# A change to a kernel

A Trainium2 kernel in Tile. Each change is traced through the code before it is run; then its result is given, and at the end why.

## The inputs

From the reference program:

~~~python
D_MODEL = 2048
BATCH = 1
SEQ = 256
DEPTH = 2
N_A_LAYERS = DEPTH // 2
N_B_LAYERS = DEPTH - N_A_LAYERS
EPS = 1e-6
SSM_EXPAND = 2
D_INNER = SSM_EXPAND * D_MODEL
SSM_HEAD_DIM = 64
SSM_HEADS = D_INNER // SSM_HEAD_DIM
SSM_GROUPS = 8
SSM_HEADS_PER_GROUP = SSM_HEADS // SSM_GROUPS
D_STATE = 128
CONV_WIDTH = 4
SSD_CHUNK = 128
D_BC = SSM_GROUPS * D_STATE
D_XBC = D_INNER + 2 * D_BC
D_IN_PROJ = D_INNER + D_XBC + SSM_HEADS
ATT_HEAD_DIM = 128
ATT_HEADS = D_MODEL // ATT_HEAD_DIM
D_ATT = ATT_HEADS * ATT_HEAD_DIM
Q_BLOCK = 128
FFN_MULT_OF = 256
D_FF = -(-8 * D_MODEL // (3 * FFN_MULT_OF)) * FFN_MULT_OF
kernel_name = 'yoco_mamba2_fox_hybrid'
_drawn_inputs = setup_inputs
def setup_inputs(seed: int = 0) -> dict:
    key = jax.random.key(seed)
    ks = jax.random.split(key, 24)
    f32 = jnp.float32
    def nrm(k, shape, scale):
        return jax.random.normal(k, shape, f32) * scale
    def gain(k, shape):
        return 1.0 + 0.02 * jax.random.normal(k, shape, f32)
    x = nrm(ks[0], (BATCH, SEQ, D_MODEL), 1.0)
    a_norm_w = gain(ks[1], (N_A_LAYERS, D_MODEL))
    a_in_proj = nrm(ks[2], (N_A_LAYERS, D_MODEL, D_IN_PROJ), D_MODEL ** -0.5)
    a_conv_w = nrm(ks[3], (N_A_LAYERS, CONV_WIDTH, D_XBC), CONV_WIDTH ** -0.5)
    a_conv_b = nrm(ks[4], (N_A_LAYERS, D_XBC), 0.02)
    dt0 = jnp.exp(jax.random.uniform(ks[5], (N_A_LAYERS, SSM_HEADS), f32, math.log(1e-3), math.log(1e-1)))
    a_dt_bias = dt0 + jnp.log(-jnp.expm1(-dt0))
    a_A_log = jnp.log(jax.random.uniform(ks[6], (N_A_LAYERS, SSM_HEADS), f32, 1.0, 16.0))
    a_D = 1.0 + 0.1 * jax.random.normal(ks[7], (N_A_LAYERS, SSM_HEADS), f32)
    a_gnorm_w = gain(ks[8], (N_A_LAYERS, D_INNER))
    a_out_proj = nrm(ks[9], (N_A_LAYERS, D_INNER, D_MODEL), D_INNER ** -0.5)
    kv_norm_w = gain(ks[10], (D_MODEL,))
    w_kvf = nrm(ks[11], (D_MODEL, 2 * D_ATT + ATT_HEADS), D_MODEL ** -0.5)
    b_f = jax.random.uniform(ks[12], (ATT_HEADS,), f32, 1.0, 4.0)
    k_norm_w = gain(ks[13], (ATT_HEAD_DIM,))
    b_norm_w = gain(ks[14], (N_B_LAYERS, D_MODEL))
    w_q = nrm(ks[15], (N_B_LAYERS, D_MODEL, D_ATT), D_MODEL ** -0.5)
    q_norm_w = gain(ks[16], (N_B_LAYERS, ATT_HEAD_DIM))
    w_o = nrm(ks[17], (N_B_LAYERS, D_ATT, D_MODEL), D_ATT ** -0.5)
    ffn_norm_w = gain(ks[18], (DEPTH, D_MODEL))
    w_gate_up = nrm(ks[19], (DEPTH, D_MODEL, 2 * D_FF), D_MODEL ** -0.5)
    w_down = nrm(ks[20], (DEPTH, D_FF, D_MODEL), D_FF ** -0.5)
    return {'x': x, 'a_norm_w': a_norm_w, 'a_in_proj': a_in_proj, 'a_conv_w': a_conv_w,
            'a_conv_b': a_conv_b, 'a_dt_bias': a_dt_bias, 'a_A_log': a_A_log, 'a_D': a_D,
            'a_gnorm_w': a_gnorm_w, 'a_out_proj': a_out_proj, 'kv_norm_w': kv_norm_w,
            'w_kvf': w_kvf, 'b_f': b_f, 'k_norm_w': k_norm_w, 'b_norm_w': b_norm_w,
            'w_q': w_q, 'q_norm_w': q_norm_w, 'w_o': w_o, 'ffn_norm_w': ffn_norm_w,
            'w_gate_up': w_gate_up, 'w_down': w_down}
def setup_inputs(seed=0):
    import zlib
    import numpy as np
    out = dict(_drawn_inputs(seed))
    spreads = {}
    factors = {'a_gnorm_w': 3.396,
     'kv_norm_w': 8.0,
     'k_norm_w': 8.0,
     'b_norm_w': 8.0,
     'q_norm_w': 8.0,
     'ffn_norm_w': 3.52}
    for name, (base, spread) in spreads.items():
        noise = np.random.default_rng([zlib.crc32(name.encode()), seed]).standard_normal(out[name].shape)
        drawn = base * np.exp(spread * noise) if base else spread * noise
        out[name] = jnp.asarray(drawn.astype(out[name].dtype))
    for name, factor in factors.items():
        out[name] = (out[name] * factor).astype(out[name].dtype)
    return out
~~~

## The kernel

This version passes the check below. Parts that the changes do not touch are left out, as marked.

~~~python
from collections import deque
from contextlib import ExitStack
import concourse.bass as bass
import concourse.tile as tile
from concourse import mybir
from concourse.masks import make_identity, make_upper_triangular
from concourse._compat import with_exitstack
F32 = mybir.dt.float32
F32R = mybir.dt.float32r
AF = mybir.ActivationFunctionType
ALU = mybir.AluOpType
AX = mybir.AxisListType
PSUM = bass.MemoryType.PSUM
DRAM = bass.MemoryType.DRAM
P = 128
T = 256
NT = T // P
DM = 2048
KD = DM // P
NB = 512
DI = 4096
G = 8
NH = 64
HPG = NH // G
HD = 64
DFF = 5632
NFB = DFF // NB
AH = 16
EPS = 1e-6
SCALE = 128.0 ** -0.5
BIG = 1e30
KT = 4
WOUT, DN0, DN1 = (4, 6), (3, 7), (3, 6, 9)
WARM = 9
RAW = 6
SPL = 4
PACE = 8
LAT = 0.4
STEP = 1.3
AHEAD = (4.0, 4.0, 4.0)
C_AN, C_F0, C_KV, C_BN, C_F1 = 0, 16, 32, 48, 64
C_GN = 80
C_QW, C_KW = 112, 113
C_CW = 114
NCOLS = C_CW + 48 * 5
R_DTB, R_AL, R_D, R_BF = 0, 64, 128, 192
NROWS = 208
class Do(tuple):
    def __add__(self, other):
        return Do(tuple(self) + tuple(other))
def E(us):
    return Do((("E", us, None),))
def V(us):
    return Do((("V", us, None),))
def A(us, table=None):
    return Do((("A", us, table),))
def Q(us):
    return Do((("Q", us, None),))
EXP, SILU = "exp", "silu"
SYNC = object()
EVAC = object()
class Task:
    def __init__(self, gen, queue, ready=0.0):
        self.gen, self.queue, self.ready = gen, queue, ready
        self.done, self.evac, self.sync, self.on, self.last = False, False, False, None, "E"
class Flow:
    def __init__(self):
        self.urgent, self.mid, self.lazy = deque(), deque(), deque()
        self.at = {"E": 0.0, "A": 0.0, "V": 0.0, "Q": 0.0}
        self.table, self.current = None, None
    def spawn(self, gen, queue=None):
        q = self.urgent if queue is None else queue
        t = Task(gen, q, max(self.at["E"], self.current.ready if self.current else 0.0))
        q.append(t)
        return t
    def work(self, eng, us, ready=0.0, table=None):
        if table is not None and table != self.table:
            self.table = table
            us += 1.3
        self.at[eng] = max(self.at[eng], ready) + us
        return self.at[eng]
    def advance(self, t):
        outer, self.current = self.current, t
        t.sync = False
        try:
            v = next(t.gen)
            if isinstance(v, Task):
                t.on = v
            elif v is SYNC:
                t.sync = True
            elif v is EVAC:
                t.evac = True
            else:
                for eng, us, table in v:
# ... lines 95 to 99 left out
    def waits(self, t):
        if t.on is not None and t.on.done:
            t.ready = max(t.ready, t.on.ready)
            t.on = None
        return t.on is not None
    def pump(self):
        for q, ahead in ((self.urgent, AHEAD[0]), (self.mid, AHEAD[1]), (self.lazy, AHEAD[2])):
            while q:
                t = q[0]
                now = self.at["E"]
                if t.done:
                    q.popleft()
                elif self.waits(t) or t.ready > now + (-LAT if t.sync else ahead):
                    break
                elif max(self.at["A"], self.at["V"]) > now + ahead:
                    return
                else:
                    self.advance(t)
    def finish_all(self, lazy=True):
        for q in (self.urgent, self.mid, self.lazy) if lazy else (self.urgent, self.mid):
            while q:
                self.finish(q[-1])
                q.popleft()
    def finish(self, t, evac=False):
        while not (t.evac if evac else t.done):
            first = t.queue[0]
            if first.done:
                t.queue.popleft()
            elif self.waits(first):
                self.finish(first.on)
            else:
                self.advance(first)
class Slot:
    def __init__(self, summed=False):
        self.tile, self.task, self.summed, self.sums, self.adder = None, None, summed, None, None
class Unit:
    def __init__(self, blk, kg, src, width, ks, step=2):
        self.blk, self.kg, self.src, self.width, self.ks = blk, kg, src, width, ks
        self.pieces = [list(range(a, min(a + step, len(ks)))) for a in range(0, len(ks), step)]
        self.raw, self.dead = None, False
class Sum:
    def __init__(self, one, other):
        self.one, self.other, self.tile, self.made = one, other, None, False
class Block:
    def __init__(self, xs, done, fills=None, wcol=None):
        self.xs, self.done, self.fills, self.wcol = xs, done, fills, wcol
        self.units, self.ps, self.task, self.after = [], None, None, None
class Cross:
    def __init__(self, left, right, parts, made):
        self.left, self.right, self.parts, self.made, self.ps = left, right, parts, made, {}
        self.order = "fdcaegb" if made else "dgacebf"
class Group:
    def __init__(self, cross, units, x, first, last):
        self.cross, self.units, self.x, self.first, self.last = cross, units, x, first, last
@with_exitstack
def kernel_body(ctx: ExitStack, tc: tile.TileContext, xT_d, x_d, cols_d, rows_d, wdt_d, win_d,
# ... lines 156 to 158 left out
    const = ctx.enter_context(tc.tile_pool(name="const", bufs=1))
    slots = ctx.enter_context(tc.tile_pool(name="slots", bufs=15))
    wraw = ctx.enter_context(tc.tile_pool(name="wraw", bufs=RAW))
    wspl = ctx.enter_context(tc.tile_pool(name="wspl", bufs=SPL))
    work = ctx.enter_context(tc.tile_pool(name="work", bufs=4))
    phase = ctx.enter_context(tc.tile_pool(name="phase", bufs=1))
    small = ctx.enter_context(tc.tile_pool(name="small", bufs=4))
    acc = ctx.enter_context(tc.tile_pool(name="acc", bufs=4, space=PSUM))
    mis = ctx.enter_context(tc.tile_pool(name="mis", bufs=4, space=PSUM))
    dram = ctx.enter_context(tc.tile_pool(name="dram", bufs=1, space=DRAM))
    uid = [0]
    def nm(s):
        uid[0] += 1
        return f"{s}_{uid[0]}"
    def slot(shape, dtype=F32, name="sl"):
        return slots.tile(shape, dtype, tag="slot", name=nm(name))
    def bank(shape):
        return mis.tile(shape, F32, tag="mis", name=nm("mis"))
    def tok(name):
        return work.tile([P, NB], F32, tag="tok", name=nm(name))
    def tiny(width, name):
        return small.tile([P, width], F32, tag=f"{name}{width}", name=nm(name))
    flow = Flow()
    spawn = flow.spawn
    def split_hi(hi, src, scal=None):
        if scal is None:
            nc.scalar.copy(out=hi, in_=src)
        else:
            nc.scalar.activation(hi, src, AF.Copy, scale=scal)
    def split_lo(hi, lo, src, scal=None):
        if scal is None:
            nc.vector.tensor_tensor(out=lo, in0=src, in1=hi.bitcast(F32), op=ALU.subtract)
        else:
            nc.vector.scalar_tensor_tensor(out=lo, in0=src, scalar=scal, in1=hi.bitcast(F32),
                                           op0=ALU.mult, op1=ALU.subtract)
    def split(hi, lo, src, scal=None):
        split_hi(hi, src, scal)
        split_lo(hi, lo, src, scal)
    cols = const.tile([P, NCOLS], F32, name="cols")
    rows = const.tile([P, NROWS], F32, name="rows")
    nc.sync.dma_start(out=cols, in_=cols_d)
    table = const.tile([P, 8], F32, name="table")
    nc.vector.memset(table, 0.0)
    nc.scalar.copy(out=table, in_=table)
    ident = const.tile([P, P], F32, name="ident")
    make_identity(nc, ident)
    triu = const.tile([P, P], F32, name="triu")
    make_upper_triangular(nc, triu)
    ones = const.tile([P, P], F32, name="ones")
    nc.gpsimd.memset(ones, 1.0)
    mhalf = const.tile([P, 4], F32, name="mhalf")
    nc.gpsimd.memset(mhalf, -0.5)
    amask = const.tile([P, 2, P], F32, name="amask")
    nc.gpsimd.memset(amask, 0.0)
    nc.gpsimd.affine_select(out=amask[:, 1, :], in_=amask[:, 1, :], compare_op=ALU.is_ge, fill=-BIG,
                            base=0, pattern=[[-1, P]], channel_multiplier=1)
    h = const.tile([P, NT, DM], F32, name="h")
    def col(i):
        return cols[:, i:i + 1]
    blocks = []
    sums = []
    def halves(b, kg, src, ks):
        w = src.rearrange("p (k n) -> p k n", n=NB)
        return [Unit(b, kg, w[:, 2 * i:2 * i + 2], NB, ks[i]) for i in range(2)]
    def wide(xs, src, done, fills=None, wcol=None):
        b = Block(xs, done, fills, wcol)
        for kg in range(len(xs)):
            b.units += halves(b, kg, src[kg], ([0, 1], [2, 3]))
        blocks.append(b)
    def narrow(xs, src, width, done, wcol=None):
        b = Block(xs, done, None, wcol)
        b.units.append(Unit(b, 0, src, width, list(range(KT * len(xs))), NB // width))
        blocks.append(b)
    def pair(xs, sources, done, fills, crossed, parts, made=False):
        both = [Block(xs, d, f) for d, f in zip(done, fills)]
        x = Cross(*both, parts, made)
        order, rights = [], []
        for kg in range(len(xs)):
            us = [halves(b, kg, src[kg], ([0, 2], [1, 3])) for b, src in zip(both, sources)]
            if kg in crossed:
                if not (made and kg > crossed[0]):
                    order += rights
                    rights = []
                (b11, b21), (b12, b22) = us
                if made:
                    c, a = Sum(b22.src, b12.src), Sum(b22.src, b21.src)
                    sums.extend((c, a))
                    first = {"f": b12, "d": b21, "c": Unit(None, kg, c, NB, [1, 3]),
                             "a": Unit(None, kg, a, NB, [1, 3]), "g": b11}
                else:
                    first = {"d": b21, "g": b11, "+": b22, "f": b12}
                order.append(Group(x, first, xs[kg], kg == crossed[0], kg == crossed[-1]))
            else:
                for b, u in zip(both, us):
                    b.units += u
                order += us[0]
                rights += us[1]
        if made and len(crossed) > 1:
            n = next(i for i in range(len(order) - 1, 0, -1) if isinstance(order[i], Group))
            both[0].after = order.pop(n)
            order.append(both[0].after)
        blocks.append(order + rights)
    def next_sum(n=1):
        for _ in range(n):
            i = next((i for i, v in enumerate(sums) if not v.made), None)
            if i is None:
                return
            for v in sums[i:i + 2]:
                if v.tile is None:
                    v.tile = dram.tile([P, 2, NB], F32, name=nm("wsum"))
                    nc.gpsimd.dma_start(out=v.tile, in_=v.one)
            nc.gpsimd.dma_start(out=sums[i].tile, in_=sums[i].other, accum_op=ALU.add)
            sums[i].made = True
    def slot_of(s):
        t = None
        while t is not s.task:
            t = s.task
            flow.finish(t)
        return s.tile
    def load(u, apart=False, before=None):
        u.raw = wraw.tile([P, len(u.ks), u.width], F32, tag="wraw", name=nm("wraw"))
        src = u.src
        if isinstance(src, Sum):
            while not src.made:
                next_sum()
            src = src.tile
        for js in u.pieces if apart else [range(len(u.ks))]:
            if before is not None:
                before([u.ks[j] for j in js])
            nc.sync.dma_start(out=u.raw[:, js[0]:js[-1] + 1, :], in_=src[:, js[0]:js[-1] + 1, :])
    def split_piece(u, js):
        n = len(js)
        us = n * u.width / 1024
        ready = flow.work("V", 1.14 * us, flow.work("A", 0.95 * us, flow.at["E"]) + LAT)
        raw = u.raw[:, js[0]:js[0] + n, :]
        wcol = u.blk.wcol
        u.dead = js is u.pieces[-1]
        if u.width < NB:
            both = wspl.tile([P, n, 2, u.width], F32R, tag="whi", name=nm("whi"))
            if wcol is not None:
                nc.vector.tensor_tensor(out=raw, in0=raw, op=ALU.mult,
                                        in1=cols[:, wcol + js[0]:wcol + js[0] + n].unsqueeze(2).to_broadcast([P, n, u.width]))
            split(both[:, :, 0, :], both[:, :, 1, :], raw)
            return both, None, ready
        hi = wspl.tile([P, n, u.width], F32R, tag="whi", name=nm("whi"))
        lo = wspl.tile([P, n, u.width], F32R, tag="wlo", name=nm("wlo"))
        if wcol is None:
            split(hi, lo, raw)
        else:
            for i, j in enumerate(js):
                split(hi[:, i, :], lo[:, i, :], raw[:, i, :], col(wcol + u.kg * KT + u.ks[j]))
        return hi, lo, ready
    def split_cross(group, name):
        us = group.units
        def add(out, in0, in1):
            flow.work("V", 1.22, flow.at["E"])
            nc.vector.tensor_tensor(out=us[out].raw, in0=us[in0].raw, in1=us[in1].raw, op=ALU.add)
        if group.cross.made:
            place, dead = {"e": "c", "b": "c"}, {"f": "f", "c": "d", "a": "a", "g": "g", "b": "c"}
            early, late = {}, {"c": ("c", "c", "d"), "e": ("c", "c", "g")}
        else:
            place, dead = {"a": "d", "c": "+", "e": "d", "b": "+"}, {"c": "g", "e": "d", "b": "+", "f": "f"}
            early = {"g": ("+", "f", "+"), "c": ("d", "f", "d")}
            late = {"d": ("d", "d", "+"), "c": ("+", "g", "d")}
        src = us[place.get(name, name)].raw
        hi = wspl.tile([P, 2, NB], F32R, tag="whi", name=nm("whi"))
        lo = wspl.tile([P, 2, NB], F32R, tag="wlo", name=nm("wlo"))
# ... lines 326 to 332 left out
        if name in dead:
            us[dead[name]].dead = True
        return hi, lo, ready
    def cross_step(group, name, parts):
# ... lines 337 to 339 left out
        s = slot_of(act)
        if act.adder is not None:
            flow.finish(act.adder)
        own = {"g": x.left.ps[0], "b": x.left.ps[1], "f": x.right.ps[0]}
        if group.first:
            if name == "d":
                flow.finish_all(False)
            x.ps[name] = own[name] if name in own else bank([P, NB])
        ps = x.ps[name]
        def a_of(part, p):
            if name in "dgb":
                k, t = {"d": (1, 0), "g": (0, 0), "b": (0, 1)}[name]
                return s[:, part, 2 * p + k, t * P:(t + 1) * P]
            return act.sums[:, "acef".index(name), part, p, :]
        for p in range(2):
            xh, xl = a_of(0, p), a_of(1, p)
            nc.tensor.matmul(ps, lhsT=xh, rhs=hi[:, p, :], start=group.first and p == 0 and name not in own, stop=False)
            nc.tensor.matmul(ps, lhsT=xh, rhs=lo[:, p, :], start=False, stop=False)
            stop = name in "gb" and x.left.after is group if name in own else group.last
            nc.tensor.matmul(ps, lhsT=xl, rhs=hi[:, p, :], start=False, stop=stop and p == 1)
        if group.last and name == "e":
            spawn(x.parts(x))
        if name == "b" and x.left.after is group:
            finish_block(x.left)
        flow.work("E", STEP)
        flow.pump()
    def finish_block(b):
        b.task = spawn(b.done(b.ps))
        if b.fills is not None:
            b.fills.task = b.task
    def stream(pre_load, pre_split):
        pieces, units = [], []
        for b in blocks:
            for u in b.units if isinstance(b, Block) else b:
                if isinstance(u, Group):
                    pieces += [(u, n) for n in u.cross.order]
                    units += u.units.values()
                else:
                    pieces += [(u, ks) for ks in u.pieces]
                    units.append(u)
        parts = {}
        loaded, dead = [0], [0]
        def load_on():
            while dead[0] < len(units) and units[dead[0]].dead:
                dead[0] += 1
            while loaded[0] < min(dead[0] + RAW, len(units)):
                i = loaded[0]
                if i in pre_load:
                    pre_load[i]()
                if i % PACE == PACE - 1:
                    next_sum()
                load(units[i], i == 0, load_x0 if i < 2 else None)
                loaded[0] += 1
        def split_to(n):
            for i in range(len(parts), min(n, len(pieces))):
                u, js = pieces[i]
                if i in pre_split:
                    pre_split[i]()
                parts[i] = split_cross(u, js) if isinstance(u, Group) else split_piece(u, js)
                load_on()
        load_on()
        split_to(SPL - 1)
        held = deque()
        for i, (u, ks) in enumerate(pieces):
            split_to(i + SPL)
            if isinstance(u, Group):
                cross_step(u, ks, parts[i])
                continue
            b = u.blk
            nk = KT * len(b.xs)
            hi, lo, ready = parts[i]
            flow.work("E", 0.0, ready)
            if u.width < NB:
                if b.ps is None:
                    b.ps = bank([2 * u.width, T])
                for j, k in enumerate(u.ks[n] for n in ks):
                    both = hi[:, j].rearrange("p a n -> p (a n)")
                    s = slot_of(b.xs[k // KT])
                    nc.tensor.matmul(b.ps, lhsT=both, rhs=s[:, 0, k % KT, :], start=k == 0, stop=False)
                    nc.tensor.matmul(b.ps, lhsT=both, rhs=s[:, 1, k % KT, :], start=False, stop=k == nk - 1)
                flow.work("E", 0.22 * len(ks))
                if ks is u.pieces[-1]:
                    b.task = spawn(b.done(b.ps))
                continue
            if b.ps is None:
                held.append(b)
                if len(held) > 2:
                    flow.finish(held.popleft().task, evac=True)
                b.ps = [acc.tile([P, u.width], F32, tag="acc", name=nm("acc")) for _ in range(NT)]
            last = b.after is None and u is b.units[-1] and ks is u.pieces[-1]
            order = [(j, t) for j in range(len(ks)) for t in range(NT)]
            if last:
                order = [(j, t) for t in range(NT) for j in range(len(ks))]
            for n, (j, t) in enumerate(order):
                k = u.kg * KT + u.ks[ks[j]]
                s = slot_of(b.xs[k // KT])
                xh = s[:, 0, k % KT, t * P:(t + 1) * P]
                xl = s[:, 1, k % KT, t * P:(t + 1) * P]
                nc.tensor.matmul(b.ps[t], lhsT=xh, rhs=hi[:, j, :], start=u is b.units[0] and ks[j] == 0, stop=False)
                nc.tensor.matmul(b.ps[t], lhsT=xh, rhs=lo[:, j, :], start=False, stop=False)
                nc.tensor.matmul(b.ps[t], lhsT=xl, rhs=hi[:, j, :], start=False,
                                 stop=last and j == len(ks) - 1)
                if n % 2 == 1:
                    flow.work("E", STEP)
# ... lines 444 to 447 left out
    def rsqrt_of(ss, n, width):
        ms = tiny(width, "ms")
        nc.vector.tensor_scalar(out=ms, in0=ss, scalar1=1.0 / n, scalar2=EPS, op0=ALU.mult, op1=ALU.add)
        r = tiny(width, "rs")
        nc.gpsimd.tensor_tensor(out=r, in0=ms, in1=mhalf[:, :width], op=ALU.pow)
        return r
    def sumsq(src, out1):
        nc.scalar.activation(tok("junk"), src, AF.Square, accum_out=out1)
    def to_slot(dst, src, wcol):
        s = dst.tile = slot([P, 2, KT, T], F32R, "xT")
        for half in range(2):
# ... lines 459 to 474 left out
            if dst.summed:
                yield from sums_of(dst, half, ps, wcol)
    def sums_of(dst, half, ps, wcol):
        y = tok("y").rearrange("p (f t) -> p f t", t=T)
        for f in range(2):
            nc.scalar.activation(y[:, f], ps[:, f, :], AF.Copy, scale=col(wcol + 2 * half + f))
        yield A(0.9)
        yield from sums_from(dst, half, y)
    def sums_from(dst, half, y):
        if half == 0:
            dst.sums = slot([P, 4, 2, 2, P], F32R, "xS")
        s = tok("xsum").rearrange("p (n t) -> p n t", t=P)
        sub = ALU.subtract
        nc.vector.tensor_tensor(out=s[:, 0], in0=y[:, 1, P:], in1=y[:, 0, P:], op=sub)
        nc.vector.tensor_tensor(out=s[:, 1], in0=y[:, 1, :P], in1=y[:, 1, P:], op=sub)
        nc.vector.tensor_tensor(out=s[:, 2], in0=y[:, 1, :P], in1=s[:, 0], op=sub)
        nc.vector.tensor_tensor(out=s[:, 3], in0=y[:, 0, :P], in1=s[:, 2], op=sub)
        yield V(0.9)
        split(dst.sums[:, :, 0, half, :], dst.sums[:, :, 1, half, :], s)
        yield A(0.6) + V(0.6)
    def add_sums(dst):
        def run():
            if not dst.task.done:
                yield dst.task
            s = dst.tile
            for half in range(2):
                y = tok("y").rearrange("p (f t) -> p f t", t=T)
                part = [s[:, i, 2 * half:2 * half + 2, :].bitcast(F32) for i in range(2)]
                nc.vector.tensor_tensor(out=y, in0=part[0], in1=part[1], op=ALU.add)
                yield V(0.66)
                yield from sums_from(dst, half, y)
        dst.adder = spawn(run(), flow.lazy)
    def h_slot(dst, j, wcol):
        yield from to_slot(dst, lambda t, f: h[:, t, (4 * j + f) * P:(4 * j + f + 1) * P],
                           None if wcol is None else wcol + 4 * j)
    def softplus(v, n):
        tmp = tok("sp")
# ... lines 512 to 514 left out
        yield V(0.15) + A(0.15, EXP)
        nc.vector.tensor_scalar(out=av, in0=u, scalar1=2.0, scalar2=None, op0=ALU.add)
        nc.vector.reciprocal(out=av, in_=av)
        nc.vector.tensor_tensor(out=z, in0=u, in1=av, op=ALU.mult)
# ... lines 519 to 523 left out
        for k in range(m - 1, 0, -1):
            nc.vector.scalar_tensor_tensor(out=q, in0=q, scalar=1.0 / (2 * k + 1), in1=z2, op0=ALU.add, op1=ALU.mult)
            if k % 3 == 0:
                yield V(0.6)
        nc.vector.scalar_tensor_tensor(out=q, in0=q, scalar=1.0, in1=z, op0=ALU.add, op1=ALU.mult)
        nc.vector.tensor_scalar(out=v, in0=v, scalar1=0.0, scalar2=None, op0=ALU.max)
        nc.vector.scalar_tensor_tensor(out=v, in0=q, scalar=2.0, in1=v, op0=ALU.mult, op1=ALU.add)
        yield V(0.6)
    def of_h(j):
        return [[h[:, t, i * NB:(i + 1) * NB] for t in range(NT)] for i in (j, j + 1)]
    def tt(out, in0, in1, op=ALU.add):
        nc.vector.tensor_tensor(out=out, in0=in0, in1=in1, op=op)
        return V(0.66)
    def parts_to_h(j):
        def run(x):
            m, ((l0, l1), (r0, r1)), sub = x.ps, of_h(j), ALU.subtract
            v, w = tok("d"), tok("w")
            nc.scalar.copy(out=v, in_=m["d"])
            yield A(0.48)
            yield tt(l0, l0, v)
            yield tt(v, m["e"], v, sub)
            yield tt(w, m["a"], v)
            yield tt(v, m["c"], v, sub)
            yield tt(r0, r0, w)
            yield tt(w, w, m["c"], sub)
            yield tt(l1, l1, v)
            yield tt(r1, r1, w)
        return run
    def out_stage(xs, w_d, wcol, crossed, summed=()):
        ss = const.tile([P, NT, 4], F32, name=nm("ss"))
        nxt = [Slot(j in summed) for j in range(4)]
        r = [None]
        def done(j):
            def run(ps):
                for t in range(NT):
                    hb = h[:, t, j * NB:(j + 1) * NB]
                    yield tt(hb, hb, ps[t])
                yield EVAC
                nxt[j].task = spawn(take(j), flow.mid)
            return run
        def take(j):
            yield SYNC
            yield from h_slot(nxt[j], j, wcol)
            for t in range(NT):
                sumsq(h[:, t, j * NB:(j + 1) * NB], ss[:, t, j:j + 1])
                yield A(0.6)
            if j == 3:
                tot = tiny(NT, "tot")
                nc.vector.tensor_reduce(out=tot, in_=ss, axis=AX.X, op=ALU.add)
                r[0] = rsqrt_of(tot, DM, NT)
        for j in (0, 2):
            pair(xs, w_d[j:j + 2], (done(j), done(j + 1)), nxt[j:j + 2], crossed, parts_to_h(j))
        return nxt, r
    def ffn_up(xs, r, gu_d, summed):
        acts = [Slot() for _ in range(NFB)]
        sub = ALU.subtract
        def parts(x):
            m = x.ps
            d, v, y, u = (tok(i) for i in ("d", "v", "y", "u"))
            x.part = d, y, v, u
            nc.scalar.copy(out=d, in_=m["d"])
            yield A(0.48)
            yield tt(v, m["e"], d, sub)
            yield tt(y, m["c"], v, sub)
            yield tt(v, m["a"], v)
            yield tt(u, v, m["c"], sub)
        def gate(x, ps):
            for t, g in enumerate(x.part[:2]):
                yield tt(g, ps[t], g)
            yield EVAC
            for t, g in enumerate(x.part[:2]):
                nc.scalar.activation(g, g, AF.Silu, scale=r[0][:, t:t + 1])
                yield A(0.6, SILU)
        def up(x, ps, nb):
            g, s = x.part[:2], x.part[2:]
            for t in range(NT):
                yield tt(s[t], ps[t], s[t])
            yield EVAC
            for t in range(NT):
                nc.vector.scalar_tensor_tensor(out=s[t], in0=s[t], scalar=r[0][:, t:t + 1], in1=g[t], op0=ALU.mult, op1=ALU.mult)
                yield V(0.66)
            yield SYNC
            yield from to_slot(acts[nb], lambda t, f: s[t][:, f * P:(f + 1) * P], None)
            if nb == NFB - 1:
                for kg in summed:
                    add_sums(acts[kg])
        for nb in range(NFB):
            x = [None]
            def took(y, x=x):
                x[0] = y
                return parts(y)
            pair(xs, gu_d[2 * nb:2 * nb + 2], (lambda ps, x=x: gate(x[0], ps), lambda ps, x=x, nb=nb: up(x[0], ps, nb)),
                 (None, acts[nb]), (1, 2) if nb < NFB - 1 else (2,), took, made=True)
        return acts
    ssm = phase.tile([P, 8, NH], F32, tag="c2", name="ssm")
    dt, a_t, acum = ssm[:, 0:2, :], ssm[:, 2:4, :], ssm[:, 4:6, :]
    aneg, ea = ssm[:, 6, :], ssm[:, 7, :]
    acT_d = dram.tile([NH, T], F32, name="acT_d")
    rstd = const.tile([P, NT], F32, name="rstd")
    xs1 = [Slot() for _ in range(4)]
    xraw = [None] * 4
    def load_x(kg):
        if kg % 2 == 0:
            xraw[kg] = slot([P, 2, KT, T], F32, "xraw")
            xraw[kg + 1] = xraw[kg]
        if kg > 0:
            nc.sync.dma_start(out=xraw[kg][:, kg % 2], in_=xT_d[:, kg * KT:(kg + 1) * KT, :])
    def load_x0(ks):
        nc.sync.dma_start(out=xraw[0][:, 0, ks[0]:ks[-1] + 1], in_=xT_d[:, ks[0]:ks[-1] + 1, :])
    def split_x(kg):
        def run():
            s = xs1[kg].tile = slot([P, 2, KT, T], F32R, "xT")
            for k in range(KT):
                split(s[:, 0, k, :], s[:, 1, k, :], xraw[kg][:, kg % 2, k, :], col(C_AN + kg * KT + k))
                yield A(0.4) + V(0.4)
        xs1[kg].task = spawn(run())
        return xs1[kg].task
    def stats():
        sq = [slot([P, 2, KT, T], F32, "sq") for _ in range(2)]
        for kg in range(4):
# ... lines 644 to 646 left out
        for a in range(2):
            nc.vector.tensor_reduce(out=red[:, a], in_=sq[a].rearrange("p g k t -> p t (g k)"), axis=AX.X, op=ALU.add)
            yield V(2.2)
        yield SYNC
        ps = bank([P, NT, 2])
# ... lines 652 to 655 left out
        ms = tiny(NT, "ms")
        nc.vector.tensor_scalar(out=ms, in0=ps[:, :, 0], scalar1=1.0 / DM, scalar2=EPS, op0=ALU.mult, op1=ALU.add)
        nc.gpsimd.tensor_tensor(out=rstd, in0=ms, in1=mhalf[:, :NT], op=ALU.pow)
        yield E(0.5) + V(0.1) + Q(0.96)
    def late_loads():
        nc.sync.dma_start(out=rows, in_=rows_d.partition_broadcast(P))
    x_v = x_d.rearrange("(t p) d -> p t d", p=P)
    def dt_done(psT):
        ps = yield from turn(psT, NH)
        for t in range(NT):
            for part, add in ((0, rows[:, R_DTB:R_DTB + NH]), (1, dt[:, t])):
                nc.vector.scalar_tensor_tensor(out=dt[:, t], in0=ps[:, t, part], scalar=rstd[:, t:t + 1],
                                               in1=add, op0=ALU.mult, op1=ALU.add)
        spawn(decay(), flow.mid)
        yield V(0.3)
    def turn(psT, n):
        raw = tok("nar")
        nc.scalar.copy(out=raw[:2 * n, :T], in_=psT)
        yield A(0.3)
        yield EVAC
        yield SYNC
        ps = bank([P, NT, 2, n])
        for t in range(NT):
            nc.tensor.transpose(ps[:, t].rearrange("p a n -> p (a n)"), raw[:2 * n, t * P:(t + 1) * P],
                                ident[:2 * n, :2 * n])
        yield E(0.2)
        return ps
# ... lines 683 to 736 left out
    btok = phase.tile([P, G, P], F32, tag="c4", name="btok")
    def bc_done(i):
        def run(ps):
            if i % 2 == 0:
                bc[i // 2] = slot([P, G, T], F32, "bc")
            dst = bc[i // 2][:, 4 * (i % 2):4 * (i % 2) + 4, :]
            yield stat[0]
            yield from conv_block(ps, 32 + 4 * i, dst)
            if i < 2:
                spawn(to_btok(i, dst), flow.mid)
        return run
    def to_btok(i, dst):
        yield SYNC
        pb = bank([P, 4, P])
        for f in range(4):
            nc.tensor.transpose(pb[:, f, :], dst[:, f, 0:P], ident)
        yield E(0.43)
        nc.scalar.copy(out=btok[:, 4 * i:4 * i + 4, :], in_=pb)
        yield A(0.5)
    xs_pair = [None] * 4
    def xs_of(g):
        return xs_pair[g // 2][:, g % 2]
    ssd_task = [None] * G
    def x_done(g):
        def run(ps):
            if g % 2 == 0:
                xs_pair[g // 2] = slot([P, 2, NT, NB], F32, "xs")
            xf = slot([P, 4, T], F32, "xf")
            yield from conv_block(ps, 4 * g, xf)
            spawn(x_back(g, xf), flow.mid)
        return run
    def x_back(g, xf):
        xg = xs_of(g)
        yield SYNC
        for t in range(NT):
            pt = bank([P, 4, P])
            for f in range(4):
                nc.tensor.transpose(pt[:, f, :], xf[:, f, t * P:(t + 1) * P], ident)
            yield E(0.43)
            nc.scalar.copy(out=xg[:, t], in_=pt.rearrange("p f q -> p (f q)"))
            yield A(0.5)
        ssd_task[g] = spawn(ssd(g), flow.lazy)
    def by_head(ap):
        return ap.rearrange("p (h d) -> p h d", d=HD)
    def per_head(ap):
        return ap.unsqueeze(2).to_broadcast([P, HPG, HD])
    def ssd(g):
# ... lines 784 to 802 left out
        cbm = phase.tile([P, NT, P], F32, tag="c15", name=nm("cbm"), bufs=4)
        nc.vector.tensor_tensor(out=cbm, in0=pc, in1=triu.unsqueeze(1).to_broadcast([P, NT, P]), op=ALU.mult)
        yield V(0.33)
        flow.current.ready = max(flow.current.ready, loaded)
# ... lines 807 to 829 left out
        for c in range(NT):
# ... lines 831 to 834 left out
            yield E(1.7)
            nc.vector.tensor_tensor(out=xg[:, c], in0=xg[:, c], in1=py, op=ALU.add)
            yield V(0.6)
        po = bank([P, NB])
        nc.tensor.matmul(po, lhsT=ct[:, P:T], rhs=x2[:, 2], start=True, stop=True)
        yield E(0.85)
        yo = x2[:, 0]
        nc.vector.tensor_tensor(out=by_head(yo), in0=by_head(po), in1=per_head(ea[:, hs]), op=ALU.mult)
        yield V(0.6)
        nc.vector.tensor_tensor(out=xg[:, 1], in0=xg[:, 1], in1=yo, op=ALU.add)
        yield V(0.6)
    ys = [Slot() for _ in range(G)]
    def z_done(g):
        def run(ps):
            if g >= 2:
                yield ys[g - 2].task
            zs = []
            for t in range(NT):
                z = tok("zs")
                nc.scalar.activation(z, ps[t], AF.Silu, scale=rstd[:, t:t + 1])
                zs.append(z)
                yield A(0.57, SILU)
            ys[g].task = spawn(gate_y(g, zs), flow.mid)
            if g == G - 1:
                for kg in WOUT:
                    add_sums(ys[kg])
        return run
    def gate_y(g, zs):
        yield ssd_task[g if g < 5 else G - 1]
        xg = xs_of(g)
        ssg = tiny(NT, "ssg")
        for t in range(NT):
            nc.vector.tensor_tensor(out=xg[:, t], in0=xg[:, t], in1=zs[t], op=ALU.mult)
            yield V(0.6)
        for t in range(NT):
            nc.scalar.activation(zs[t], xg[:, t], AF.Square, accum_out=ssg[:, t:t + 1])
            yield A(0.6)
        rg = rsqrt_of(ssg, NB, NT)
        yield V(0.08) + Q(0.96)
        for t in range(NT):
            nc.scalar.activation(xg[:, t], xg[:, t], AF.Copy, scale=rg[:, t:t + 1])
            yield A(0.6)
        yield SYNC
        yield from to_slot(ys[g], lambda t, f: xg[:, t, f * P:(f + 1) * P], C_GN + 4 * g)
    def load_h():
        for t in range(NT):
            nc.sync.dma_start(out=h[:, t], in_=x_v[:, t])
    for i in range(2):
        wide(xs1, win_d[i], bc_done(i))
    narrow(xs1, wdt_d, NH, dt_done)
    for i in range(2, 4):
        wide(xs1, win_d[i], bc_done(i))
    for g in range(G):
        wide(xs1, win_d[4 + g], x_done(g))
    for g in range(G):
        wide(xs1, win_d[12 + g], z_done(g))
    xs2, r2 = out_stage(ys, wout_d, C_F0, WOUT, summed=(1, 2))
    act0 = ffn_up(xs2, r2, gu0_d, DN0)
    xsq, r3 = out_stage(act0, dn0_d, None, DN0)
    qT, kT, cub, oT = [None] * 2, [None] * 2, [None] * 2, [Slot() for _ in range(4)]
    at = {}
    def qk_done(j, wc, dst):
        def run(ps):
            if dst is qT and j == 0:
                r3sq = at["r3sq"] = phase.tile([P, NT], F32, tag="r3sq", name="r3sq")
                nc.vector.tensor_tensor(out=r3sq, in0=r3[0], in1=r3[0], op=ALU.mult)
                at["r3"] = phase.tile([P, NT], F32, tag="r3", name="r3")
                nc.vector.tensor_copy(out=at["r3"], in_=r3[0])
            if j % 2 == 0:
                dst[j // 2] = slot([P, 8, T], F32, "qkT")
            rr, r3sq = at["r3"], at["r3sq"]
            sqs = []
            for t in range(NT):
                sq = tok("sq")
                nc.scalar.activation(sq, ps[t], AF.Square)
                sqs.append(sq)
                yield A(0.48)
            rs = []
            for t in range(NT):
                s4 = tiny(4, "s")
                nc.vector.tensor_reduce(out=s4, in_=sqs[t].rearrange("p (h d) -> p h d", d=P), axis=AX.X, op=ALU.add)
                nc.vector.tensor_scalar(out=s4, in0=s4, scalar1=r3sq[:, t:t + 1], scalar2=None, op0=ALU.mult)
                rs.append(rsqrt_of(s4, P, 4))
                yield V(0.85) + Q(0.96)
            for t in range(NT):
                nc.vector.tensor_scalar(out=rs[t], in0=rs[t], scalar1=rr[:, t:t + 1], scalar2=None, op0=ALU.mult)
                nc.vector.tensor_tensor(out=sqs[t].rearrange("p (h d) -> p h d", d=P),
                                        in0=ps[t].rearrange("p (h d) -> p h d", d=P),
                                        in1=rs[t].unsqueeze(2).to_broadcast([P, 4, P]), op=ALU.mult)
                yield V(0.75)
            yield EVAC
            yield SYNC
            for t in range(NT):
                pt = bank([P, 4, P])
                for f in range(4):
                    nc.tensor.transpose(pt[:, f, :], sqs[t][:, f * P:(f + 1) * P], ident)
                yield E(0.43)
                nc.scalar.activation(dst[j // 2][:, 4 * (j % 2):4 * (j % 2) + 4, t * P:(t + 1) * P], pt, AF.Copy,
                                     scale=col(wc))
                yield A(0.57)
            if dst is kT:
                at["k", j].done, at["k", j].ready = True, flow.current.ready
            if dst is kT and j == 0:
                for i in (0, 2):
                    at["sm", i] = spawn(softmax(i), flow.lazy)
        return run
    def f_done(psT):
        ps = yield from turn(psT, AH)
        lf = phase.tile([P, NT, AH], F32, tag="lf", name="lf")
        cum = at["cum"] = phase.tile([P, NT, AH], F32, tag="cum", name="cum")
        for t in range(NT):
            for part, add in ((0, rows[:, R_BF:R_BF + AH]), (1, lf[:, t])):
                nc.vector.scalar_tensor_tensor(out=lf[:, t], in0=ps[:, t, part], scalar=at["r3"][:, t:t + 1],
                                               in1=add, op0=ALU.mult, op1=ALU.add)
        spawn(gates(lf, cum), flow.mid)
        yield V(0.2)
    def gates(lf, cum):
# ... lines 952 to 968 left out
        cuT_d = dram.tile([AH, T], F32, name="cuT_d")
# ... lines 970 to 974 left out
    PARTS = ((0, slice(0, P)), (1, slice(P, 3 * P)))
    def softmax(h0):
# ... lines 977 to 979 left out
        if h0 == 0:
            at["cm"] = phase.tile([P, 2, 3 * P], F32, tag="c4", name="cm")
# ... lines 982 to 1012 left out
        for hh in heads:
# ... lines 1014 to 1017 left out
            at["pT", hh] = phase.tile([P, 3, P], F32, tag="c15", name=nm("pT"), bufs=4)
            nc.scalar.copy(out=at["pT", hh], in_=pp[hh])
            yield A(0.37)
    def v_done(j):
        def run(ps):
            v = slot([P, NT, NB], F32, "v")
            for t in range(NT):
                nc.scalar.activation(v[:, t], ps[t], AF.Copy, scale=at["r3"][:, t:t + 1])
                yield A(0.57)
            oT[j].task = spawn(values(j, v), flow.mid)
            if j == 2:
                add_sums(oT[j])
        return run
    def values(j, v):
        s = oT[j].tile = slot([P, 2, KT, T], F32R, "oT")
        yield SYNC
        for i in range(4):
            hh = 4 * j + i
            yield at["sm", hh - hh % 2]
            yield SYNC
            pT = at["pT", hh]
            po = bank([P, T])
            vs = [v[:, t, i * P:(i + 1) * P] for t in range(NT)]
            nc.tensor.matmul(po[:, 0:P], lhsT=vs[0], rhs=pT[:, 0, :], start=True, stop=True)
            nc.tensor.matmul(po[:, P:T], lhsT=vs[0], rhs=pT[:, 1, :], start=True, stop=False)
            nc.tensor.matmul(po[:, P:T], lhsT=vs[1], rhs=pT[:, 2, :], start=False, stop=True)
            if hh % 2 == 1 and hh + 3 < AH:
                at["sm", hh + 3] = spawn(softmax(hh + 3), flow.lazy)
            yield E(0.64)
            split(s[:, 0, i, :], s[:, 1, i, :], po)
            yield A(0.4) + V(0.4)
    for j in range(4):
        at["k", j] = Task(None, None)
    for j in range(4):
        wide(xsq, wq_d[j], qk_done(j, C_QW, qT), wcol=C_BN)
    narrow(xsq, wf_d, AH, f_done, C_KV)
    for kind, j in ("k0", "v0", "k1", "v1", "k2", "k3", "v2", "v3"):
        j = int(j)
        if kind == "k":
            wide(xsq, wk_d[j], qk_done(j, C_KW, kT), wcol=C_KV)
        else:
            wide(xsq, wv_d[j], v_done(j), wcol=C_KV)
    xs4, r4 = out_stage(oT, wo_d, C_F1, (2,), summed=(1, 2))
    act1 = ffn_up(xs4, r4, gu1_d, DN1)
    out_v = out_d.rearrange("(t p) d -> p t d", p=P)
    def final(j):
        def run(ps):
            cs = slice(j * NB, (j + 1) * NB)
            for t in range(NT):
                nc.vector.tensor_tensor(out=h[:, t, cs], in0=h[:, t, cs], in1=ps[t], op=ALU.add)
                nc.sync.dma_start(out=out_v[:, t, cs], in_=h[:, t, cs])
                yield V(0.6)
        return run
    for j in (0, 2):
        pair(act1, dn1_d[j:j + 2], (final(j), final(j + 1)), (None, None), DN1, parts_to_h(j))
    pre_load = {2 * i: (lambda i=i: load_x(i)) for i in range(4)}
    pre_load[10] = late_loads
    pre_load[24] = load_h
    pre_split = {0: lambda: flow.advance(split_x(0)), 1: lambda: flow.advance(xs1[0].task),
                 2: lambda: flow.finish(xs1[0].task)}
    for i in range(1, 4):
        pre_split[2 * i + 1] = lambda i=i: flow.finish(split_x(i))
    pre_split[8] = lambda: stat.append(spawn(stats()))
    blocks[0].units[0].pieces = [[0], [1]]
    warm = bank([P, P])
    for _ in range(WARM):
        nc.tensor.matmul(warm, lhsT=ident, rhs=ident, start=True, stop=True)
    stream(pre_load, pre_split)
PAIRED = (0, 2, 1, 3)
def _blocks(w, order=(0, 1, 2, 3)):
    import numpy as np
    k, n = w.shape
    w = w.reshape(k // 512, KT, P, n // NB, NB)[:, order]
    return np.ascontiguousarray(w.transpose(3, 0, 2, 1, 4)).reshape(n // NB, k // 512, P, KT * NB)
def _narrow(w):
    import numpy as np
    k, n = w.shape
    return np.ascontiguousarray(w.reshape(k // P, P, n).transpose(1, 0, 2))
def _cols(v):
    return v.reshape(-1, P).T
def _layout(i):
# ... lines 1099 to 1109 left out
    def gu(w):
        g, u = _blocks(w[:, :DFF], PAIRED), _blocks(w[:, DFF:], PAIRED)
        return np.stack([g, u], axis=1).reshape(2 * NFB, 4, P, KT * NB)
    kvf = i["w_kvf"]
    return {
# ... lines 1115 to 1131 left out
def kernel(**inputs):
# ... lines 1133 to 1139 left out
    for name, a in _layout(inputs).items():
        a = _np.ascontiguousarray(a)
        arrays[f"in_{name}_dram"] = a
        args.append(nc.dram_tensor(f"in_{name}_dram", a.shape, _mybir.dt.from_np(a.dtype), kind="ExternalInput").ap())
    args.append(nc.dram_tensor("out_0_dram", (T, DM), _mybir.dt.float32, kind="ExternalOutput").ap())
# ... lines 1145 to 1149 left out
~~~

## The check

Each version is built for the chip and then run in the instruction-level simulator with its race detector on. The run must end, and the outputs must be finite and agree with the reference within bounds. A version can fail by a data race, a semaphore race, a deadlock, NaN or inf, wrong values, a read of memory that it has not written, or a refusal by the build. The simulator fills memory that was never written with NaN and refuses most reads of bytes that still belong to an earlier tile. Tile gives a tile its slot at its first write; tiles of one tag take their slots in the order in which the code first writes them, while other ready work may be reordered; a deadlock over slots is found when the kernel is built.

## Change 1, to the kernel above

~~~diff
--- before.py
+++ after.py
@@ -34,7 +34,7 @@
 WARM = 9
 RAW = 6
 SPL = 4
-PACE = 8
+PACE = (224, 6, 12)
 LAT = 0.4
 STEP = 1.3
 AHEAD = (4.0, 4.0, 4.0)
@@ -258,17 +258,15 @@
             both[0].after = order.pop(n)
             order.append(both[0].after)
         blocks.append(order + rights)
-    def next_sum(n=1):
-        for _ in range(n):
-            i = next((i for i, v in enumerate(sums) if not v.made), None)
-            if i is None:
-                return
-            for v in sums[i:i + 2]:
-                if v.tile is None:
-                    v.tile = dram.tile([P, 2, NB], F32, name=nm("wsum"))
-                    nc.gpsimd.dma_start(out=v.tile, in_=v.one)
-            nc.gpsimd.dma_start(out=sums[i].tile, in_=sums[i].other, accum_op=ALU.add)
-            sums[i].made = True
+    def next_sum():
+        new = next((v for v in sums if v.tile is None), None)
+        old = next((v for v in sums if v.tile is not None and not v.made), None)
+        if new is not None:
+            new.tile = dram.tile([P, 2, NB], F32, name=nm("wsum"))
+            nc.sync.dma_start(out=new.tile, in_=new.one)
+        if old is not None:
+            nc.gpsimd.dma_start(out=old.tile, in_=old.other, accum_op=ALU.add)
+            old.made = True
     def slot_of(s):
         t = None
         while t is not s.task:
@@ -386,7 +384,8 @@
                 i = loaded[0]
                 if i in pre_load:
                     pre_load[i]()
-                if i % PACE == PACE - 1:
+                pace = PACE[1] if i < PACE[0] else PACE[2]
+                if i % pace == pace - 1:
                     next_sum()
                 load(units[i], i == 0, load_x0 if i < 2 else None)
                 loaded[0] += 1
@@ -549,7 +548,7 @@
             yield tt(l1, l1, v)
             yield tt(r1, r1, w)
         return run
-    def out_stage(xs, w_d, wcol, crossed, summed=()):
+    def out_stage(xs, w_d, wcol, crossed, summed=(), later=()):
         ss = const.tile([P, NT, 4], F32, name=nm("ss"))
         nxt = [Slot(j in summed) for j in range(4)]
         r = [None]
@@ -571,6 +570,8 @@
                 tot = tiny(NT, "tot")
                 nc.vector.tensor_reduce(out=tot, in_=ss, axis=AX.X, op=ALU.add)
                 r[0] = rsqrt_of(tot, DM, NT)
+                for kg in later:
+                    add_sums(nxt[kg])
         for j in (0, 2):
             pair(xs, w_d[j:j + 2], (done(j), done(j + 1)), nxt[j:j + 2], crossed, parts_to_h(j))
         return nxt, r
@@ -585,12 +586,15 @@
             yield A(0.48)
             yield tt(v, m["e"], d, sub)
             yield tt(y, m["c"], v, sub)
+        def parts_of_up(x):
+            m, v, u = x.ps, *x.part[2:]
             yield tt(v, m["a"], v)
             yield tt(u, v, m["c"], sub)
         def gate(x, ps):
             for t, g in enumerate(x.part[:2]):
                 yield tt(g, ps[t], g)
             yield EVAC
+            yield from parts_of_up(x)
             for t, g in enumerate(x.part[:2]):
                 nc.scalar.activation(g, g, AF.Silu, scale=r[0][:, t:t + 1])
                 yield A(0.6, SILU)
@@ -613,7 +617,7 @@
                 x[0] = y
                 return parts(y)
             pair(xs, gu_d[2 * nb:2 * nb + 2], (lambda ps, x=x: gate(x[0], ps), lambda ps, x=x, nb=nb: up(x[0], ps, nb)),
-                 (None, acts[nb]), (1, 2) if nb < NFB - 1 else (2,), took, made=True)
+                 (None, acts[nb]), (1, 2) if 0 < nb < NFB - 1 else (2,), took, made=True)
         return acts
     ssm = phase.tile([P, 8, NH], F32, tag="c2", name="ssm")
     dt, a_t, acum = ssm[:, 0:2, :], ssm[:, 2:4, :], ssm[:, 4:6, :]
@@ -888,7 +892,7 @@
         wide(xs1, win_d[4 + g], x_done(g))
     for g in range(G):
         wide(xs1, win_d[12 + g], z_done(g))
-    xs2, r2 = out_stage(ys, wout_d, C_F0, WOUT, summed=(1, 2))
+    xs2, r2 = out_stage(ys, wout_d, C_F0, WOUT, summed=(2,), later=(1,))
     act0 = ffn_up(xs2, r2, gu0_d, DN0)
     xsq, r3 = out_stage(act0, dn0_d, None, DN0)
     qT, kT, cub, oT = [None] * 2, [None] * 2, [None] * 2, [Slot() for _ in range(4)]
@@ -1057,7 +1061,7 @@
             wide(xsq, wk_d[j], qk_done(j, C_KW, kT), wcol=C_KV)
         else:
             wide(xsq, wv_d[j], v_done(j), wcol=C_KV)
-    xs4, r4 = out_stage(oT, wo_d, C_F1, (2,), summed=(1, 2))
+    xs4, r4 = out_stage(oT, wo_d, C_F1, (2,), summed=(2,), later=(1,))
     act1 = ffn_up(xs4, r4, gu1_d, DN1)
     out_v = out_d.rearrange("(t p) d -> p t d", p=P)
     def final(j):
~~~

### Trace

1. Hunks in order.
 - `PACE` becomes a tuple of three numbers.
 - `next_sum` handles one new and one old sum per call. The copy into `new.tile` (DRAM, [P, 2, 512]) moves from the gpsimd queue to sync; the accumulate stays on gpsimd.
 - `load_on` picks pace 6 below unit 224, and 12 from there.
 - `out_stage` gains `later`, which spawns `add_sums` from `take(3)` (tag `tok`, tag `slot`).
 - `parts` loses two vector operations, which run as `parts_of_up` in `gate` (`mis` banks a and c, tok `v` and `u`).
 - Pair nb=0 is crossed at kg 2 only.
 - Two callers change to `summed=(2,), later=(1,)`.

2. `next_sum`, run by hand. Call 1: `new`=sum 0, `old`=None (chosen before the tile is set), so sum 0 is copied. Call 2: sum 1 is copied and sum 0 accumulated. Call 3: sum 2 copied, sum 1 accumulated. Last call: `new` is None and the last sum is accumulated. Could `while not src.made: next_sum()` spin? Every call takes the first tiled unmade sum, so it advances towards `src`; it ends. The total is 2 + 9·4 + 2 = 40 per FFN, 80 in all, and the loop in `load` makes up any shortfall in pace.

3. Is the accumulate ordered after the copy, now that the queues differ? The Trainium skill's DMA page says that an accumulate reads its destination and writes it later with nothing holding the bytes, so the earlier DMA's semaphore must be waited on. `new.tile` and `old.tile` are the same tracked `dram.tile`; the tile layer derives the read/write dependencies and makes the semaphore waits across queues. The later `load` from `src.tile` is ordered by the same tracking. Operand legality: the copy is F32 to F32 without accumulate, so HWDGE is allowed; `accum_op` stays on gpsimd, where the page requires it. Each row is 4 KiB contiguous over 128 partitions, so descriptors are few. The sources are external inputs, present from the start.

4. Do the DRAM tiles collide in a pool with bufs=1? Each has its own `nm("wsum")` name, and at most one copied unmade sum exists between calls. The older code copied two before accumulating the first, which a shared single slot would not permit. Separate tiles are established.

5. nb=0 with `crossed=(2,)`. In `pair`: kg0 left, kg1 left, then rights of kg0 and kg1 at kg2, the group `fdcaegb`, kg3 left, kg3 rights. `both[0].after` stays None since `len(crossed)` is 1, so the left block ends at `u is b.units[-1]`. `own` needs `x.left.ps` and `x.right.ps`: kg0 left and the kg0 rights allocate them before the group. The own banks are started by the kg0 matmuls (`ks[j] == 0`), and the group uses `name not in own` for `start`. This covers all of kg 0, 1, 3 as plain products and kg 2 as crossed, so the sum is complete. Only sums of `xs[2]` are read, which `summed=(2,)` makes.

6. From nb=1 to nb=9, kg 1 reads `act.sums` of `xs2[1]`. Who writes it? `add_sums(nxt[1])`, spawned in `take(3)`. Left kg3 of nb=0 calls `slot_of(b.xs[3])`, which finishes `take(3)`, so `adder` is set well before nb=1. `cross_step` then runs `flow.finish(act.adder)`. `add_sums` rebuilds the value as hi + lo from the tile, already scaled by `wcol`, and `sums_from` assigns `dst.sums`. The unit and lambda objects hold no stale copy.

7. `slot` tag, 15 buffers. During nb=9: 4 xs + 2 sums + acts 0..8 = 15. `acts[9]` is first written in `up` after nb=9's matmuls; nb=10 crosses kg 2 only, so the sums tile of `xs[1]` is free by then. The late creation of that sums tile does not raise the peak. The xs4 stage counts alike.

8. `parts` and `gate` arithmetic. Formerly v=e−d, y=c−v, v=v+a, u=v−c. Now the first two happen in `parts`, the other two in `gate`, before `up` adds `ps` to v and u. `gate` alters only d and y in between. `parts`, `gate` and `up` share the urgent queue, served from its head, so `x.part` exists and u is written before `up`. Each `tt` has one PSUM input.

9. `mis` banks: d, c, a, e fill all four. a and c now stay until `gate`. Who asks for a bank in between? The previous pair's `to_slot` and the takes are finished by `flow.finish_all(False)` at the first d; the next bank request is `up`'s `to_slot`, behind `gate` in the queue. The next pair's d again finishes `gate`. The `held` finish only needs EVAC, but the rest of `gate` stays at the queue head. No cycle in banks.

10. `tok` tag, 4 buffers. Between `parts` and `gate`, d, v, y hold three, and u is first written late. Can another tok writer slip in? The only candidate is the lazy `add_sums`, with `y` and `xsum` live together. If it were issued in that window, `xsum` would need a fifth slot: d is read last in `up`, which overwrites v after u has read it, and u would queue behind `xsum`. That would be a cycle. So the timing in `flow` decides.

11. Timing at nb=0. Call T0 the spawn of `done(3)`. Eight plain pieces of 2.6 us precede the group, so the group starts near T0+21 and `parts` near T0+27. `done(3)` costs 1.3 of V, and the two takes some 5 to 7 us of V and A each, next to splits of 1.14 V per piece; `add_sums` is spawned around T0+10. It needs about 4.3 of V and 1.2 of A, and `pump` lets tasks run 4 us ahead of E. The lazy queue is otherwise empty there, and a `break` on mid still reaches lazy. Even after d's `finish_all(False)` there are several pumps before e. So it is emitted whole before `parts`, with some 10 us to spare. The same tail (kg3 left, kg3 rights) precedes nb=0 of the second FFN. For nb≥1 the adder is finished by force before any group. The left-out lines of `advance`, `to_slot` and `pump`'s neighbours hold exact costs; the margin is an estimate.

12. Raw buffers: the nb=0 group is the shape already used at nb=10, with the same `dead` order and five units within RAW=6. No gap found.

13. Weighing: no certain fault. The riskiest new access is the late `add_sums` on `xs[1]`: its data is closed by `flow.finish(act.adder)`, its tok slots only by the modelled schedule of step 11. A deadlock over `tok` is the residual risk; a pass is forecast.

Verdict before the run: it passes the check (chance of passing: 77 in 100).

### Result

The version deadlocked.

~~~text
DeadlockException: Deadlock detected!
Tile xsum_1146_6266 (needed by I-6267, InstTensorTensor from kernel.py::487) is waiting for a slot of tag 'tok' of pool 'work' (bufs=4); all of that tag's slots are held by d_1135_6225, v_1136_6226, y_1137_6227, y_1145_6264.
Tile wraw_1149_6275 (needed by I-6276, InstDMACopy from kernel.py::286) is waiting for a slot of tag 'wraw' of pool 'wraw' (bufs=6); all of that tag's slots are held by wraw_1123_6183, wraw_1124_6185, wraw_1130_6204, wraw_1134_6217, wraw_1141_6236, wraw_1144_6248.
Tile acc_1160_6341 (needed by I-6343, InstMatmult from kernel.py::437) is waiting for a slot of tag 'acc' of pool 'acc' (bufs=4); all of that tag's slots are held by acc_1068_5923, acc_1069_5924, acc_1090_6037, acc_1091_6038.
If the tiles on a line above must be live at the same time, raise bufs= for their tag or give some of them another tag.
  line 1149, in kernel: with _tile.TileContext(nc) as tc:
~~~

## Trying a fix

Step 10 found this fault: `d_1135`, `v_1136`, `y_1137` and the adder's `y_1145` fill the four `tok` slots, `xsum_1146` waits, and `u` is unwritten. Step 11's margin failed. The repair must finish `xs[1].adder` before `parts` takes its tiles; `took` runs exactly then.

~~~diff
--- before.py
+++ after.py
@@ -615,4 +615,7 @@
             x = [None]
             def took(y, x=x):
+                for s in xs:
+                    if s.adder is not None:
+                        flow.finish(s.adder)
                 x[0] = y
                 return parts(y)
~~~

The finish at `d` completes `take(3)`, so the adder exists when `took` runs at `e`; its two `y` and two `xsum` are then written before `d`, `v`, `y`, `u`, in both FFNs. It adds no tile and waits on none of `parts`. For later `nb` the loop does nothing. The remaining risk is a later fault hidden by this one, such as the `mis` banks `a` and `c` held until `gate`; a pass is likelier. Chance of passing: 80 in 100.

The patched version passed the check.

The run confirms that finishing the adder before `parts` takes its tiles removes the deadlock; the patched version was not run on a chip. It is a cure, because the order is now in the code and not in the modelled schedule. At nb=0 it issues what is left of the adder ahead of `parts`, and it keeps every hunk. The "must" of the try is too strong: the message also names a higher `bufs=`, which was not run. Writing `u` in `parts` again, not run either, would not remove the danger, because `parts` yields between its first writes and the adder could still be issued there. No hunk was tested alone.

## Why change 1 failed

The deciding rule is the code's and the check's: four buffers, first writes in code order. `parts` keeps d, v and y alive until `up`, which comes behind `u`; an adder issued in between needs two tiles of the same tag.

In the original kernel `xs2[1]` was `summed`, so its sums were made in `to_slot` and no adder ran there; `parts` also wrote `u` itself.

On a chip. The build stops while the instructions are being ordered, so no program exists and nothing reaches a chip.

The trace in hindsight. Step 11 dismissed the cycle of step 10 wrongly: "So it is emitted whole before `parts`, with some 10 us to spare." It took a hand estimate of the modelled times for a forced order. The few numbers left free between `u` and the adder's last `y` suggest that only the adder's second half came out late.

The printed code gave no guarantee. In nb=0, `cross_step` finishes only the adder of its own `act`, `xs2[2]`, which is None. `d` calls `finish_all(False)`, which skips lazy. `pump` serves lazy last and returns outright at `max(self.at["A"], self.at["V"]) > now + ahead`. Step 11 counted "several pumps before e" without testing that return, though seven pieces at 1.14 of V (the figure of `split_piece`; that of `split_cross` is left out) plus two adds at 1.22 make 10.42 against 7 × 1.3 = 9.1 of E. Which `return` or `break` delayed the adder was not traced by a run.

Step 6 credits left kg3 with finishing `take(3)`; the group's `d` already does so earlier. Step 13 called this residual and still forecast a pass.

To carry over. When a change defers the first write of one tile of a full tag and adds a lazily queued task using that tag, check that the code keeps that task's first writes from falling after the other tiles have taken their slots and before their last reads, for example by a forced `finish`, or that the tag has buffers enough for both. Here `flow` settles the order of the code from its modelled times, and an estimate of those times by hand does not show that order.
